# A change to a kernel

A Trainium2 kernel in raw Bass. Each change is traced through the code before it is run; then its result is given, and at the end why.

## The inputs

From the reference program:

~~~python
D_MODEL = 1024
BATCH = 1
SEQ = 256
DEPTH = 2
N_MIXERS = 2
N_HEADS = 16
HEAD_DIM = D_MODEL // N_HEADS
MOBA_BLOCK = 256
MOBA_TOPK = 3
Q_CHUNK = 128
POOL_WINDOWS = (2, 4, 8, 16)
N_POOL_GROUPS = len(POOL_WINDOWS)
POOL_GROUP_DIM = D_MODEL // N_POOL_GROUPS
D_FF = ((8 * D_MODEL // 3 + 127) // 128) * 128
N_ATTN_LAYERS = (DEPTH + N_MIXERS - 1) // N_MIXERS
N_POOL_LAYERS = DEPTH // N_MIXERS
EPS = 1e-6
NEG = -1e30
kernel_name = "hybrid_moba_pool_macaron"
_drawn_inputs = setup_inputs
def setup_inputs(seed: int = 0) -> dict:
    key = jax.random.key(seed)
    ks = jax.random.split(key, 11)
    f32 = jnp.float32
    x = jax.random.normal(ks[0], (BATCH, SEQ, D_MODEL), f32)
    ln_gains = 1.0 + 0.02 * jax.random.normal(ks[1], (DEPTH, 3, D_MODEL), f32)
    ffn_w_gate = jax.random.normal(ks[2], (DEPTH, 2, D_MODEL, D_FF), f32) * D_MODEL ** -0.5
    ffn_w_up = jax.random.normal(ks[3], (DEPTH, 2, D_MODEL, D_FF), f32) * D_MODEL ** -0.5
    ffn_w_down = jax.random.normal(ks[4], (DEPTH, 2, D_FF, D_MODEL), f32) * D_FF ** -0.5
    attn_w_qkv = jax.random.normal(ks[5], (N_ATTN_LAYERS, D_MODEL, 3 * D_MODEL), f32) * D_MODEL ** -0.5
    attn_w_o = jax.random.normal(ks[6], (N_ATTN_LAYERS, D_MODEL, D_MODEL), f32) * D_MODEL ** -0.5
    pool_w = jax.random.normal(ks[7], (N_POOL_LAYERS, N_POOL_GROUPS, POOL_GROUP_DIM, POOL_GROUP_DIM), f32) * POOL_GROUP_DIM ** -0.5
    pool_scale = 1.0 + 0.1 * jax.random.normal(ks[8], (N_POOL_LAYERS, D_MODEL), f32)
    final_gain = 1.0 + 0.02 * jax.random.normal(ks[9], (D_MODEL,), f32)
    return {"x": x, "ln_gains": ln_gains, "ffn_w_gate": ffn_w_gate, "ffn_w_up": ffn_w_up,
            "ffn_w_down": ffn_w_down, "attn_w_qkv": attn_w_qkv, "attn_w_o": attn_w_o,
            "pool_w": pool_w, "pool_scale": pool_scale, "final_gain": final_gain}
def setup_inputs(seed=0):
    import zlib
    import numpy as np
    out = dict(_drawn_inputs(seed))
    spreads = {}
    factors = {}
    for name, (base, spread) in spreads.items():
        noise = np.random.default_rng([zlib.crc32(name.encode()), seed]).standard_normal(out[name].shape)
        drawn = base * np.exp(spread * noise) if base else spread * noise
        out[name] = __import__('jax').numpy.asarray(drawn.astype(out[name].dtype))
    for name, factor in factors.items():
        out[name] = (out[name] * factor).astype(out[name].dtype)
    return out
~~~

## The kernel

This version passes the check below. Parts that the changes do not touch are left out, as marked.

~~~python
from contextlib import ExitStack
import concourse.bass as bass
from concourse import mybir
def build_trunk(nc, x_in, ln_gains, w_gate, w_up, w_down, w_qkv, w_o, pool_w, pool_scale, final_gain, out):
    f32 = mybir.dt.float32
    f32r = mybir.dt.float32r
    ALU = mybir.AluOpType
    ACT = mybir.ActivationFunctionType
    AX = mybir.AxisListType
    P = 128
    SEQ, D = x_in.shape[1], x_in.shape[2]
    F = w_gate.shape[3]
    DC = D // P
    FC = F // P
    TT = SEQ // P
    DB = DC // 2
    GW = 256
    GM = GW // P
    GROUPS = F // GW
    HD = 64
# ... lines 21 to 23 left out
    WINDOWS = (2, 4, 8, 16)
    NPG = len(WINDOWS)
    EPS = 1e-6
    NEG = -1e30
    ROWS = DC * GW
    RAW = 3
    SPL = 4
    EARLY = 6
    DOWN_CHUNKS = [min(DC, FC - c) for c in range(0, FC, DC)]
    assert F % GW == 0 and SEQ == 2 * P and GM * D == ROWS and D % (2 * P) == 0
    GU_TILES = 2 * GROUPS
    DOWN_TILES = DB * len(DOWN_CHUNKS)
    FFN_TILES = GU_TILES + DOWN_TILES
    ATT_TILES = 4 * QUADS
    COUNTS = 3 + 3 * NPG
    CONSTS = COUNTS + 1 + 5 + NPG * 3 * TT
    FFN0, ATT0, FFN1 = 0, FFN_TILES, FFN_TILES + ATT_TILES
    FFN2 = FFN1 + FFN_TILES
    POOL0 = FFN2 + FFN_TILES
    FFN3 = POOL0 + 1
    TILES = FFN3 + FFN_TILES
# ... lines 45 to 50 stand in the diff
    def down_bank(f, d):
        return (gu_half(f, GROUPS) + d) % 8
    def stats_bank(norm):
        return {0: 7, 1: 4, 2: 7, 3: 3, 4: 4, 5: 7, 6: 0}[norm]
    ctx = ExitStack()
    with ctx:
        def sb(name, shape, dt=f32):
            return ctx.enter_context(nc.sbuf_tensor(name, shape, dt))
        def sem(name):
            return ctx.enter_context(nc.semaphore(name))
        raw = sb("raw", [P, RAW, ROWS])
        w_hi = sb("w_hi", [P, SPL, ROWS], f32r)
        w_lo = sb("w_lo", [P, SPL, ROWS], f32r)
        x = sb("x", [P, DC, SEQ])
        xg = sb("xg", [P, DC, 2, SEQ], f32r)
        xg_hi, xg_lo = xg[:, :, 0, :], xg[:, :, 1, :]
        h_all = sb("h_all", [P, FC, 2, SEQ], f32r)
        o_hi, o_lo = h_all[:, 0:DC, 0, :], h_all[:, 0:DC, 1, :]
        gains_rows = sb("gains_rows", [64, P])
        gains = sb("gains", [P, 64])
        ident = sb("ident", [P, P])
        ones = sb("ones", [P, P])
        sq_sum = sb("sq_sum", [P, SEQ])
# ... lines 74 to 78 left out
        half_rstd = sb("half_rstd", [P, SEQ])
# ... lines 80 to 84 left out
        xn = scratch[:, :, :].rearrange("p c (m t) -> p (c m) t", m=GM)
# ... lines 86 to 90 left out
        sq = soft[:, :, :, :].rearrange("p a b c -> p (a b c)")[:, 0:DC * SEQ].rearrange("p (d t) -> p d t", d=DC)
# ... lines 92 to 98 left out
        psum = ctx.enter_context(nc.psum_tensor("psum", [P, 8, 2 * SEQ], f32))
        def bank(b):
            return psum[:, b, :]
        def acc_bank(b):
            return psum[:, b, :].rearrange("p (m t) -> p m t", m=2)
        def main_part(b, count):
            return psum[:, b:b + count, 0:SEQ]
        def corr_part(b, count):
            return psum[:, b:b + count, SEQ:2 * SEQ]
        def y_acc(d):
            return psum[:, 4 + d // 2, (d % 2) * SEQ:(d % 2 + 1) * SEQ]
        raw_loaded = [sem(f"raw_loaded{r}") for r in range(RAW)]
        consts_loaded = sem("consts_loaded")
# ... lines 112 to 117 stand in the diff
        hi_split = sem("hi_split")
        lo_split = sem("lo_split")
        tile_used = sem("tile_used")
        gate_corr = sem("gate_corr")
        gate_sum = sem("gate_sum")
# ... lines 123 to 130 left out
        y_corr = sem("y_corr")
        y_sum = sem("y_sum")
        y_scaled = sem("y_scaled")
        x_T = sem("x_T")
# ... lines 135 to 138 left out
        x_done = sem("x_done")
        xg_hi_done = sem("xg_hi_done")
        xg_lo_done = sem("xg_lo_done")
        sq_done = sem("sq_done")
        sq_added = sem("sq_added")
        sq_sum_done = sem("sq_sum_done")
        stats_done = sem("stats_done")
        inv_mean_done = sem("inv_mean_done")
# ... lines 147 to 150 left out
        gains_T = sem("gains_T")
# ... lines 152 to 166 left out
        xn_done = sem("xn_done")
        out_T = sem("out_T")
# ... lines 169 to 190 left out
        POOL_SCALE_COL = 6 * DC
        def gain(norm, d):
            return gains[:, GAIN_COL[norm] + d:GAIN_COL[norm] + d + 1]
# ... lines 194 to 197 left out
        def wait_y(eng, f, d):
            if d % 2 == 0:
                eng.wait_ge(y_done, DB * f + d // 2 + 1)
            else:
                eng.wait_ge(tile_used, down_tile(f, d // 2, len(DOWN_CHUNKS) - 1) + 1)
        def wait_pair(eng, norm, c):
            if norm == 0:
                if c < DB - 1:
                    eng.wait_ge(x_T, c + 1)
                else:
                    eng.wait_ge(x_T_last, 1)
            elif norm == 2:
                if c < DB - 1:
                    eng.wait_ge(wo_pair, c + 1)
                else:
                    eng.wait_ge(tile_used, FFN1)
            else:
                if c < DB - 1:
                    eng.wait_ge(pool_pair, c + 1)
                else:
                    eng.wait_ge(pooled, 1)
        block = ctx.enter_context(nc.Block())
# ... lines 220 to 226 stand in the diff
                if n >= RAW:
                    sp.wait_ge(lo_split, n - RAW + 1)
                dst = raw[:, n % RAW, 0:tile_size(n)]
                sp.dma_start(dst_shape(dst), src).then_inc(raw_loaded[n % RAW], 16)
            def cols(dst):
                return dst.rearrange("p (k f) -> p k f", f=GW)
            def rows(dst):
                return dst.rearrange("p (m d) -> p m d", m=GM)
            def ffn(f, layer, side):
                n0 = FFN_BASE[f]
                g, u, dn = gate_v[layer, side], up_v[layer, side], down_v[layer, side]
                for j in range(GROUPS):
# ... lines 239 to 244 stand in the diff
                    else:
                        load(n0 + 2 * j, cols, g[:, :, group])
                    load(n0 + 2 * j + 1, cols, u[:, :, group])
                for pair in range(DB):
                    for part, chunks in enumerate(DOWN_CHUNKS):
                        load(down_tile(f, pair, part), cols,
                             dn[:, DC * part:DC * part + chunks, pair * GW:(pair + 1) * GW])
            ffn(0, 0, 0)
            for j in range(QUADS):
                for s in range(3):
                    load(ATT0 + 3 * j + s, cols, qkv_v[0][:, :, s * D + j * GW:s * D + (j + 1) * GW])
# ... lines 256 to 266 left out
            sp.wait_ge(out_written, 16 * TT)
        @block.gpsimd
        def _(pool):
            built = [0]
            def step(ins):
                built[0] += 1
                ins.then_inc(consts_built, 1)
# ... lines 274 to 278 left out
            def late_consts():
# ... lines 280 to 293 left out
                pool.wait_ge(x_done, DC)
                for g, w in enumerate(WINDOWS):
                    for st in range(TT):
# ... lines 297 to 301 left out
                        step(pool.tensor_tensor(b[:, st * P:(st + 1) * P], b[:, st * P:(st + 1) * P],
                                                ident[:, :], ALU.subtract))
# ... lines 304 to 306 left out
        def _(pe):
            def weights(n):
                pe.wait_ge(lo_split, n + 1)
            def mm(out, stationary, moving, start=False, stop=False):
                return nc.tensor.matmul(out, stationary, moving, start=start, stop=stop, skip_group_check=True)
            def passes(out, hi, lo, rhi, rlo, start, stop):
                mm(out, hi, rhi, start=start)
                mm(out, hi, rlo)
                return mm(out, lo, rhi, stop=stop)
# ... lines 316 to 330 stand in the diff
                    n = n0 + 2 * j + side
                    b = gu_half(f, j) + GM * side
                    hi, lo = col_tile(w_hi, n), col_tile(w_lo, n)
                    for k in ks:
                        if j == 0 and side == 0:
                            pe.wait_ge(xg_lo_done, norm * DC + k + 1)
                        if n == FFN0:
                            if k < DC - 2:
                                pe.wait_ge(piece_lo, k // 2 + 1)
                            else:
                                pe.wait_ge(lo_split, 1)
                        for m in range(GM):
                            cols = slice(m * P, (m + 1) * P)
                            last = split_product(b + m, hi[:, k, cols], lo[:, k, cols], xg[:, k], k == 0, k == DC - 1)
                    if k == DC - 1:
                        last.then_inc(tile_used, 1)
                def gate_up(j):
                    for side, summed in enumerate((gate_sum, up_sum)):
# ... lines 349 to 354 stand in the diff
                        n = down_tile(f, pair, part)
                        weights(n)
                        hi, lo = col_tile(w_hi, n), col_tile(w_lo, n)
                        for e in range(2):
                            b = down_bank(f, 2 * pair + e)
                            for c in range(chunks):
                                k = DC * part + c
# ... lines 362 to 377 stand in the diff
                        pe.wait_ge(x_done, DC * norm + 4)
                    column_chunks(0, 0, range(EARLY))
                    column_chunks(0, 1, range(EARLY))
# ... lines 381 to 388 stand in the diff
                pe.wait_ge(up_sum, g0 + GROUPS - 1)
                down(0)
                down(1)
                pe.wait_ge(gate_sum, g0 + GROUPS)
                pe.wait_ge(up_sum, g0 + GROUPS)
# ... lines 394 to 402 stand in the diff
                    last = nc.tensor.transpose(y_acc(d)[:, t * P:(t + 1) * P], x_tok[:, t, d * P:(d + 1) * P],
                                               ident[:, :])
                if d % 2 and d < DC - 1:
                    last.then_inc(x_T, 1)
            last.then_inc(x_T_last, 1)
# ... lines 408 to 410 left out
            def column_product(n, b, norm=None, stats_norm=None):
                hi, lo = col_tile(w_hi, n), col_tile(w_lo, n)
                for k in range(DC):
# ... lines 414 to 417 left out
                    for m in range(GM):
                        cols = slice(m * P, (m + 1) * P)
                        last = passes(acc_bank(b)[:, m, :], hi[:, k, cols], lo[:, k, cols], xg_hi[:, k, :],
                                      xg_lo[:, k, :], start=(k == 0 and m == 0), stop=(k == DC - 1))
                last.then_inc(tile_used, 1)
            def row_product(n, src_hi, src_lo, first=False, final=False, halfway=None):
                hi, lo = row_tile(w_hi, n), row_tile(w_lo, n)
                for d in range(DC):
                    if halfway and d == DC // 2:
                        halfway()
                    for m in range(GM):
                        cols = slice(d * P, (d + 1) * P)
                        last = passes(y_acc(d), hi[:, m, cols], lo[:, m, cols], src_hi[:, m, :], src_lo[:, m, :],
                                      start=(first and m == 0 and d % 2 == 0), stop=(final and m == GM - 1))
                    if final and d % 2 and d < DC - 1:
                        last.then_inc(wo_pair, 1)
                last.then_inc(tile_used, 1)
            def qkv_tile(j, s, norm=None, stats_norm=None):
# ... lines 436 to 439 left out
                elif s == 0:
                    pe.wait_ge(x_done, DC + 6)
# ... lines 442 to 444 left out
                hi, lo = col_tile(w_hi, n), col_tile(w_lo, n)
                for t in range(TT):
                    toks = slice(t * P, (t + 1) * P)
                    for k in range(DC):
# ... lines 449 to 451 left out
                        last = mm(out, xg_lo[:, k, toks], hi[:, k, :], stop=(k == DC - 1))
                last.then_inc(tile_used, 1)
# ... lines 454 to 462 left out
            def scores(j, half):
# ... lines 464 to 466 left out
                for hh in heads:
                    H = QH * j + hh
# ... lines 469 to 472 left out
                for q, keys, cols in ((slice(0, P), slice(0, P), slice(0, P)),
                                      (slice(P, SEQ), slice(0, SEQ), slice(P, SC))):
                    for hh in heads:
                        last = mm(bank(head_bank(j, hh))[:, cols], q_sb[head_rows(hh), j % 2, half, q],
                                                k_sb[head_rows(hh), j % 2, half, keys], start=True, stop=True)
                last.then_inc(score_done, 2)
            def transposes(j, half):
                for hh in (2 * half, 2 * half + 1):
                    H = QH * j + hh
                    pe.wait_ge(prob_done, H + 1)
                    s = bank(head_bank(j, hh))
                    for b in range(3):
                        last = nc.tensor.transpose(s[:, b * P:(b + 1) * P], prob[:, H % 2, b * P:(b + 1) * P],
                                                   ident[:, :])
                    last.then_inc(probT_done, 1)
            def values(j, half):
# ... lines 489 to 494 left out
                for t, toks, cols in ((0, slice(0, SEQ), slice(0, SEQ)), (1, slice(P, SEQ), slice(SEQ, SC))):
                    for hh in heads:
                        last = nc.tensor.matmul(acc_bank(o_bank(j))[head_rows(hh), half, toks],
# ... lines 498 to 500 left out
                last.then_inc(pv_done, 2)
# ... lines 502 to 525 left out
            weights(POOL0)
            pe.wait_ge(x_done, 4 * DC + 4)
            whi = w_hi[:, POOL0 % SPL, :].rearrange("p (g m e) -> p g m e", g=NPG, m=GM)
            wlo = w_lo[:, POOL0 % SPL, :].rearrange("p (g m e) -> p g m e", g=NPG, m=GM)
            for g in range(NPG):
                pe.wait_ge(xg_lo_done, 4 * DC + GM * (g + 1))
                for t in range(TT):
                    toks = slice(t * P, (t + 1) * P)
                    for m in range(GM):
                        k = GM * g + m
                        out = psum[:, g, t * GW:(t + 1) * GW]
# ... lines 537 to 544 stand in the diff
                g, m = d // GM, d % GM
                if m == 0:
                    pe.wait_ge(pool_u_scaled, g + 1)
                reach = P + WINDOWS[g] - 1
                mm(y_acc(d)[:, 0:reach], pool_u[:, g, 0, m * P:(m + 1) * P], band[:, g, 0, 0:reach], start=(d % 2 == 0))
                last = mm(y_acc(d)[:, P:SEQ], pool_u[:, g, 1, m * P:(m + 1) * P], band[:, g, 1, P:SEQ], stop=True)
                if d % 2 and d < DC - 1:
# ... lines 552 to 564 stand in the diff
                if n >= TILES:
                    return
                act.wait_ge(raw_loaded[n % RAW], 16 * (n // RAW + 1))
                if n >= SPL:
                    act.wait_ge(tile_used, n - SPL + 1)
# ... lines 570 to 577 stand in the diff
                nc.scalar.activation(sq[:, pair, :], x[:, pair, :], ACT.Square).then_inc(sq_done, 1)
            def root(norm, r=rstd):
                act.wait_ge(inv_mean_done, norm + 1)
                nc.scalar.activation(r[:, :], r[:, :], ACT.Sqrt).then_inc(root_done, 1)
            def y_copy(f, d):
                wait_y(act, f, d)
                nc.scalar.activation(y_sb[:, d % 2, :], psum[:, down_bank(f, d), SEQ:2 * SEQ],
                                     ACT.Copy).then_inc(y_corr, 1)
            def gate_up(f):
                n0, g0 = FFN_BASE[f], f * GROUPS
                for j in range(GROUPS):
                    b = gu_half(f, j)
                    act.wait_ge(tile_used, n0 + 2 * j + 1)
                    nc.scalar.activation(g_sb, corr_part(b, GM), ACT.Copy).then_inc(gate_corr, 1)
# ... lines 592 to 594 left out
                    act.wait_ge(tile_used, n0 + 2 * j + 2)
                    nc.scalar.activation(u_sb, corr_part(b + GM, GM), ACT.Copy).then_inc(up_corr, 1)
                    split_hi(n0 + 2 * j + 1 + SPL)
                    act.wait_ge(h_done, g0 + j + 1)
                    nc.scalar.activation(h_all[:, GM * j:GM * (j + 1), 0, :], h_sb, ACT.Copy).then_inc(h_hi_done, 1)
            def finish_chunk(f, d):
                if f < 3:
                    round_chunk(NEXT_NORM[f], d)
                else:
                    act.wait_ge(x_done, DC * NEXT_NORM[f] + d + 1)
                    nc.scalar.activation(xn[:, d, :], x[:, d, :], ACT.Copy, scale=gain(6, d)).then_inc(xn_done, 1)
            def down(f):
                for pair in range(DB):
                    n = down_tile(f, pair, 0)
# ... lines 609 to 615 stand in the diff
                        split_hi(n + 2 + SPL)
# ... lines 617 to 623 stand in the diff
                    round_chunk(norm, 2 * c)
                    round_chunk(norm, 2 * c + 1)
                    square_x(norm, c)
            norms = ln_gains.rearrange("l s (c p) -> (l s c) p", p=P)
            nrows = norms.shape[0]
            act.dma_start(gains_rows[0:nrows, :], norms).then_inc(consts_loaded, 16)
            act.dma_start(gains_rows[nrows:nrows + DC, :],
                          pool_scale[0].rearrange("(c p) -> c p", p=P)).then_inc(consts_loaded, 16)
            act.dma_start(gains_rows[nrows + DC:nrows + 2 * DC, :],
                          final_gain.rearrange("(c p) -> c p", p=P)).then_inc(consts_loaded, 16)
# ... lines 634 to 636 left out
            act.wait_ge(gains_done, 1)
            for c in range(DB):
                round_chunk(0, 2 * c)
                round_chunk(0, 2 * c + 1)
                act.wait_ge(piece_loaded[c] if c < DB - 1 else raw_loaded[0], 16)
# ... lines 642 to 648 stand in the diff
            split_hi(3)
            root(0)
            gate_up(0)
            down(0)
# ... lines 653 to 660 left out
            def copy_probT(j, hh):
                H = QH * j + hh
                act.wait_ge(probT_done, H + 1)
                nc.scalar.activation(probT[:, H % 2, :], bank(head_bank(j, hh))[:, 0:SC],
                                     ACT.Copy).then_inc(probT_copied, 1)
            split_hi(ATT0 + SPL)
            split_hi(ATT0 + 1 + SPL)
            for j in range(QUADS):
# ... lines 669 to 675 left out
                split_hi(ATT0 + 3 * j + 4 + SPL)
                act.wait_ge(pv_done, QH * (j + 1))
                nc.scalar.activation(o_hi[:, GM * j:GM * (j + 1), :], acc_bank(o_bank(j)),
                                     ACT.Copy).then_inc(o_hi_done, 1)
            split_hi(ATT0 + ATT_TILES - 2 + SPL)
            mixer_boundary(2, FFN1)
            split_hi(ATT0 + ATT_TILES - 1 + SPL)
            root(2)
            gate_up(1)
            down(1)
            root(3)
# ... lines 687 to 693 stand in the diff
                for t in range(TT):
# ... lines 695 to 701 stand in the diff
            root(6, rstd_p)
            act.wait_ge(out_T, 1)
            act.wait_ge(rstd_done, 7)
            for t in range(TT):
                nc.scalar.activation(x_tok[:, t, 0:512], bank(4 + 2 * t), ACT.Copy,
                                     scale=rstd_p[:, t:t + 1]).then_inc(out_scaled_act, 1)
        @block.vector
        def _(dve):
            def split_lo(n):
                if n >= TILES:
                    return
                dve.wait_ge(hi_split, n + 1)
                size = tile_size(n)
                nc.vector.tensor_tensor(w_lo[:, n % SPL, 0:size], raw[:, n % RAW, 0:size],
# ... lines 716 to 733 stand in the diff
                steps[0] += 1
                ins.then_inc(newton, 1)
                dve.wait_ge(newton, steps[0])
            def inverse_mean(norm, cols=slice(0, SEQ + TT)):
                dve.wait_ge(stats_done, norm + 1)
                newton_step(nc.vector.tensor_scalar(mean[:, cols], psum[:, stats_bank(norm), cols], 1.0 / D, EPS,
                                                    ALU.mult, ALU.add))
                nc.vector.reciprocal(rstd[:, cols], mean[:, cols]).then_inc(inv_mean_done, 1)
            def refine_rstd(norm, cols=slice(0, SEQ + TT)):
                r, m, rr = rstd[:, cols], mean[:, cols], rms_sq[:, cols]
                dve.wait_ge(root_done, norm + 1)
                newton_step(nc.vector.tensor_tensor(rr, r, r, ALU.mult))
                newton_step(nc.vector.scalar_tensor_tensor(out=rr, in0=rr, scalar=-0.5, in1=m,
                                                           op0=ALU.mult, op1=ALU.mult))
                nc.vector.scalar_tensor_tensor(out=r, in0=rr, scalar=1.5, in1=r,
                                               op0=ALU.add, op1=ALU.mult).then_inc(rstd_done, 1)
                dve.wait_ge(rstd_done, norm + 1)
            rstd_m = rstd_t.unsqueeze(1).broadcast_to([P, GM, SEQ])
            def gate_up(f):
                n0, g0 = FFN_BASE[f], f * GROUPS
                nc.vector.tensor_scalar(half_rstd[:, :], rstd_t, 0.5, None, ALU.mult).then_inc(half_rstd_done, 1)
                for j in range(GROUPS):
                    b = gu_half(f, j)
                    dve.wait_ge(gate_corr, g0 + j + 1)
                    nc.vector.tensor_tensor(g_sb, main_part(b, GM), g_sb, ALU.add).then_inc(gate_sum, 1)
                    dve.wait_ge(gate_sum, g0 + j + 1)
                    nc.vector.tensor_tensor(g_sb, g_sb, rstd_m, ALU.mult).then_inc(gate_scaled, 1)
                    split_lo(n0 + 2 * j + SPL)
                    dve.wait_ge(up_corr, g0 + j + 1)
                    nc.vector.tensor_tensor(u_sb, main_part(b + GM, GM), u_sb, ALU.add).then_inc(up_sum, 1)
                    dve.wait_ge(up_sum, g0 + j + 1)
                    dve.wait_ge(silu_done, g0 + j + 1)
                    nc.vector.tensor_tensor(h_sb, s_sb, u_sb, ALU.mult).then_inc(h_done, 1)
                    split_lo(n0 + 2 * j + 1 + SPL)
                    dve.wait_ge(h_hi_done, g0 + j + 1)
                    nc.vector.tensor_tensor(h_all[:, GM * j:GM * (j + 1), 1, :], h_sb,
                                            h_all[:, GM * j:GM * (j + 1), 0, :].bitcast(f32),
                                            ALU.subtract).then_inc(h_lo_done, 1)
# ... lines 772 to 781 stand in the diff
                norm = NEXT_NORM[f]
                dve.wait_ge(half_rstd_done, f + 1)
# ... lines 784 to 790 stand in the diff
                        add_y(f, d)
                        if pair == DB - 1 and f < 3:
                            rest_chunk(norm, d)
                    if pair < DB - 1:
                        split_lo(n + 2 + SPL)
# ... lines 796 to 813 stand in the diff
                                                                     op0=ALU.mult, op1=ALU.add)
                        else:
                            ins = nc.vector.scalar_tensor_tensor(out=xs, in0=pair, scalar=scalar, in1=xs,
                                                                 op0=ALU.mult, op1=ALU.add)
                        ins.then_inc(x_done, 2)
# ... lines 819 to 841 stand in the diff
            refine_rstd(0)
            dve.wait_ge(consts_built, COUNTS)
            nc.vector.reciprocal(count[:, :, :], count[:, :, :]).then_inc(inv_cnt_done, 1)
            gate_up(0)
            down(0)
            inverse_mean(1)
            refine_rstd(1)
            def qkv_scale(j, s):
                dve.wait_ge(tile_used, ATT0 + 3 * j + s + 1)
                if s == 0:
                    ins = nc.vector.scalar_tensor_tensor(out=q_sb[:, j % 2], in0=acc_bank(0), scalar=HD ** -0.5,
                                                         in1=rstd_m, op0=ALU.mult, op1=ALU.mult)
                elif s == 1:
                    ins = nc.vector.tensor_tensor(k_sb[:, j % 2], acc_bank(1), rstd_m, ALU.mult)
                else:
                    for t in range(TT):
                        ins = nc.vector.tensor_scalar(v_sb[:, j % 2, t, :], psum[:, 2, t * GW:(t + 1) * GW],
                                                      rstd_p[:, t:t + 1], None, ALU.mult)
                ins.then_inc(qkv_scaled, 1)
            def bias_and_max(j, hh):
                H = QH * j + hh
# ... lines 863 to 865 left out
                nc.vector.scalar_tensor_tensor(out=score[:, b, :], in0=dist[:, :], scalar=-slope,
                                               in1=bank(head_bank(j, hh))[:, 0:SC], op0=ALU.mult,
                                               op1=ALU.add).then_inc(score_biased, 1)
# ... lines 869 to 872 left out
            def normalise(H):
# ... lines 874 to 878 left out
                nc.vector.tensor_scalar(prob[:, b, P:SC], prob[:, b, P:SC], row_inv[:, b, 1:2], None,
                                        ALU.mult).then_inc(prob_done, 1)
# ... lines 881 to 885 left out
            for j in range(QUADS):
# ... lines 887 to 901 left out
                nc.vector.tensor_tensor(o_lo[:, GM * j:GM * (j + 1), :], acc_bank(o_bank(j)),
                                        o_hi[:, GM * j:GM * (j + 1), :].bitcast(f32),
                                        ALU.subtract).then_inc(o_lo_done, 1)
            mixer_boundary(2, 1.0)
            split_lo(ATT0 + ATT_TILES - 2 + SPL)
            split_lo(ATT0 + ATT_TILES - 1 + SPL)
            inverse_mean(2)
            refine_rstd(2)
            gate_up(1)
            down(1)
            inverse_mean(3)
            refine_rstd(3)
            gate_up(2)
# ... lines 915 to 923 stand in the diff
            inverse_mean(6, slice(SEQ, SEQ + TT))
            refine_rstd(6, slice(SEQ, SEQ + TT))
            dve.wait_ge(out_T, 1)
            dve.wait_ge(rstd_done, 7)
            for t in range(TT):
                nc.vector.tensor_scalar(x_tok[:, t, 512:1024], bank(5 + 2 * t), rstd_p[:, t:t + 1], None,
                                        ALU.mult).then_inc(out_scaled_dve, 1)
# ... lines 931 to 947 left out
~~~

## The check

Each version is built for the chip and then run in the instruction-level simulator with its race detector on. The run must end, and the outputs must be finite and agree with the reference within bounds. A version can fail by a data race, a semaphore race, a deadlock, NaN or inf, wrong values, a read of memory that it has not written, or a refusal by the build. The simulator fills memory that was never written with NaN and refuses most reads of bytes that still belong to an earlier tile.

## Change 1, to the kernel above

~~~diff
--- before.py
+++ after.py
@@ -45,6 +45,7 @@
     FFN_BASE = (FFN0, FFN1, FFN2, FFN3)
     FFN_NORM = (0, 2, 3, 5)
     NEXT_NORM = (1, 3, 4, 6)
+    FOLDS = (0, 1, 2, 3, 5)
     FIRST_HALF = (0, 0, 1, 0)
     def gu_half(f, j):
         return 4 * ((j + FIRST_HALF[f]) % 2)
@@ -112,6 +113,8 @@
         x_loaded = [sem(f"x_loaded{c}") for c in range(2)]
         piece_loaded = [sem(f"piece_loaded{c}") for c in range(DB - 1)]
         piece_hi = sem("piece_hi")
+        half_hi = sem("half_hi")
+        half_lo = sem("half_lo")
         warm = sem("warm")
         piece_lo = sem("piece_lo")
         consts_built = sem("consts_built")
@@ -220,7 +223,7 @@
         @block.sync
         def _(sp):
             x_v = x_in[0].rearrange("(t p) d -> p t d", p=P)
-            for c in range(2):
+            def load_x(c):
                 half = slice(c * D // 2, (c + 1) * D // 2)
                 sp.dma_start(x_tok[:, :, half], x_v[:, :, half]).then_inc(x_loaded[c], 16)
             def load(n, dst_shape, src):
@@ -239,6 +242,8 @@
                     group = slice(j * GW, (j + 1) * GW)
                     if n0 + j == FFN0:
                         for c in range(DB):
+                            if c % 2 == 0:
+                                load_x(c // 2)
                             pair = slice(2 * c, 2 * c + 2)
                             sp.dma_start(cols(raw[:, 0, :])[:, pair, :], g[:, pair, group]) \
                               .then_inc(piece_loaded[c] if c < DB - 1 else raw_loaded[0], 16)
@@ -316,15 +321,30 @@
             def split_product(b, hi, lo, both, start, stop):
                 mm(psum[:, b, :], hi, both.rearrange("p s t -> p (s t)"), start=start)
                 return mm(psum[:, b, SEQ:2 * SEQ], lo, both[:, 0, :], stop=stop)
+            def token_squares(norm, c):
+                b = stats_bank(norm)
+                pe.wait_ge(sq_done, norm * DB + c + 1)
+                for t in range(TT):
+                    for d in (2 * c, 2 * c + 1):
+                        last = mm(psum[:, b, SEQ + t:SEQ + t + 1], sq[:, d, t * P:(t + 1) * P], ones[:, 0:1],
+                                  start=(d == 0 and t == 0), stop=(d == DC - 1))
+                if c == DB - 1:
+                    last.then_inc(stats_done, 1)
             def statistics(norm):
                 b = stats_bank(norm)
-                pe.wait_ge(sq_sum_done, norm + 1)
-                if norm not in (4, 6):
-                    mm(psum[:, b, 0:SEQ], ones[:, :], sq_sum[:, :], start=True, stop=True)
+                pe.wait_ge(sq_sum_done, FOLDS.index(norm) + 1)
+                mm(psum[:, b, 0:SEQ], ones[:, :], sq_sum[:, :], start=True, stop=True)
                 for t in range(TT):
                     last = mm(psum[:, b, SEQ + t:SEQ + t + 1], sq_sum[:, t * P:(t + 1) * P], ones[:, 0:1],
                               start=True, stop=True)
                 last.then_inc(stats_done, 1)
+            def out_transposes(d):
+                pe.wait_ge(xn_done, max(d + 1, 5))
+                for t in range(TT):
+                    last = nc.tensor.transpose(psum[:, 4 + 2 * t + d // 4, (d % 4) * P:(d % 4 + 1) * P],
+                                               xn[:, d, t * P:(t + 1) * P], ident[:, :])
+                if d == DC - 1:
+                    last.then_inc(out_T, 1)
             def ffn(f):
                 n0, norm, g0 = FFN_BASE[f], FFN_NORM[f], f * GROUPS
                 def column_chunks(j, side, ks):
@@ -349,6 +369,8 @@
                         weights(n0 + 2 * j + side)
                         if j >= 2:
                             pe.wait_ge(summed, g0 + j - 1)
+                        elif side == 1:
+                            pe.wait_ge(inv_mean_done, norm + 1)
                         column_chunks(j, side, range(DC))
                 def down(pair):
                     for part, chunks in enumerate(DOWN_CHUNKS):
@@ -362,16 +384,27 @@
                                 if pair == 0 and e == 0 and k % GM == 0:
                                     pe.wait_ge(h_lo_done, g0 + k // GM + 1)
                                 cols = slice(e * P, (e + 1) * P)
-                                last = split_product(b, hi[:, c, cols], lo[:, c, cols], h_all[:, k], k == 0, k == FC - 1)
+                                if f == 3 and pair == DB - 1:
+                                    last = passes(main_part(b, 1), hi[:, c, cols], lo[:, c, cols], h_all[:, k, 0, :],
+                                                  h_all[:, k, 1, :], k == 0, k == FC - 1)
+                                else:
+                                    last = split_product(b, hi[:, c, cols], lo[:, c, cols], h_all[:, k], k == 0,
+                                                         k == FC - 1)
                             if part == len(DOWN_CHUNKS) - 1 and e == 0:
                                 last.then_inc(y_done, 1)
                         last.then_inc(tile_used, 1)
+                        if f == 3 and pair == DB - 1 and part < len(DOWN_CHUNKS) - 1:
+                            for d in ((0, 1, 2, 3), (4, 5))[part]:
+                                out_transposes(d)
+                                if d % 2:
+                                    token_squares(6, d // 2)
                 if f == 0:
                     column_chunks(0, 0, range(DC))
+                    pe.wait_ge(half_lo, 1)
+                    column_chunks(0, 1, range(DC // 2))
                     weights(n0 + 1)
-                    column_chunks(0, 1, range(DC // 2))
+                    column_chunks(0, 1, range(DC // 2, DC))
                     statistics(norm)
-                    column_chunks(0, 1, range(DC // 2, DC))
                 else:
                     weights(n0 + 1)
                     if f == 2:
@@ -381,8 +414,6 @@
                     column_chunks(0, 0, range(EARLY, DC))
                     statistics(norm)
                     column_chunks(0, 1, range(EARLY, DC))
-                pe.wait_ge(stats_done, norm + 1)
-                pe.wait_ge(inv_mean_done, norm + 1)
                 for j in range(1, GROUPS):
                     gate_up(j)
                 pe.wait_ge(gate_sum, g0 + GROUPS - 1)
@@ -394,9 +425,10 @@
                 for pair in range(2, DB):
                     down(pair)
             pe.wait_ge(consts_built, 2)
-            pe.wait_ge(consts_loaded, 48)
-            nc.tensor.transpose(psum[:, 0, 0:64], gains_rows[:, :], ident[0:64, 0:64]).then_inc(gains_T, 1)
             for d in range(DC):
+                if d == DC // 2:
+                    pe.wait_ge(consts_loaded, 48)
+                    nc.tensor.transpose(psum[:, 0, 0:64], gains_rows[:, :], ident[0:64, 0:64]).then_inc(gains_T, 1)
                 if d % (DC // 2) == 0:
                     pe.wait_ge(x_loaded[d // (DC // 2)], 16)
                 for t in range(TT):
@@ -537,8 +569,13 @@
                         mm(out, xg_hi[:, k, toks], whi[:, g, m, :], start=(m == 0))
                         mm(out, xg_hi[:, k, toks], wlo[:, g, m, :])
                         last = mm(out, xg_lo[:, k, toks], whi[:, g, m, :], stop=(m == GM - 1))
-            last.then_inc(tile_used, 1)
-            statistics(4)
+                if g == NPG - 1:
+                    last.then_inc(tile_used, 1)
+                if g == 1:
+                    for c in range(DB - 1):
+                        token_squares(4, c)
+                if g == 2:
+                    token_squares(4, DB - 1)
             pe.wait_ge(inv_mean_done, 5)
             pe.wait_ge(consts_built, CONSTS)
             for d in range(DC):
@@ -552,13 +589,9 @@
                     last.then_inc(pool_pair, 1)
             last.then_inc(pooled, 1)
             ffn(3)
-            for d in range(DC):
-                pe.wait_ge(xn_done, d + 1)
-                for t in range(TT):
-                    last = nc.tensor.transpose(psum[:, 4 + 2 * t + d // 4, (d % 4) * P:(d % 4 + 1) * P],
-                                               xn[:, d, t * P:(t + 1) * P], ident[:, :])
-            last.then_inc(out_T, 1)
-            statistics(6)
+            out_transposes(DC - 2)
+            out_transposes(DC - 1)
+            token_squares(6, DB - 1)
         @block.scalar
         def _(act):
             def split_hi(n):
@@ -570,8 +603,13 @@
                 size = tile_size(n)
                 nc.scalar.activation(w_hi[:, n % SPL, 0:size], raw[:, n % RAW, 0:size], ACT.Copy).then_inc(hi_split, 1)
             def round_chunk(norm, d):
-                act.wait_ge(x_done, DC * norm + d + 1)
-                nc.scalar.activation(xg_hi[:, d, :], x[:, d, :], ACT.Copy, scale=gain(norm, d)).then_inc(xg_hi_done, 1)
+                if norm == 0:
+                    wait_pair(act, 0, d // 2)
+                    src = y_acc(d)
+                else:
+                    act.wait_ge(x_done, DC * norm + d + 1)
+                    src = x[:, d, :]
+                nc.scalar.activation(xg_hi[:, d, :], src, ACT.Copy, scale=gain(norm, d)).then_inc(xg_hi_done, 1)
             def square_x(norm, c):
                 act.wait_ge(x_done, DC * norm + 2 * c + 2)
                 pair = slice(2 * c, 2 * c + 2)
@@ -609,7 +647,8 @@
                     split_hi(n + SPL)
                     split_hi(n + 1 + SPL)
                     for d in (2 * pair, 2 * pair + 1):
-                        y_copy(f, d)
+                        if f < 3 or pair < DB - 1:
+                            y_copy(f, d)
                         if pair == DB - 1:
                             finish_chunk(f, d)
                     if pair < DB - 1:
@@ -617,7 +656,7 @@
                         finish_chunk(f, 2 * pair)
                         finish_chunk(f, 2 * pair + 1)
                     square_x(NEXT_NORM[f], pair)
-                    if pair == DB - 1:
+                    if pair == DB - 1 and f != 2:
                         split_hi(n + 2 + SPL)
             def mixer_boundary(norm, n):
                 for c in range(DB):
@@ -642,7 +681,11 @@
                 piece = slice(2 * c * GW, (2 * c + 2) * GW)
                 nc.scalar.activation(w_hi[:, 0, piece], raw[:, 0, piece],
                                      ACT.Copy).then_inc(piece_hi if c < DB - 1 else hi_split, 1)
-            split_hi(1)
+            act.wait_ge(raw_loaded[1], 16)
+            for half in range(2):
+                nc.scalar.activation(w_hi[:, 1, half * ROWS // 2:(half + 1) * ROWS // 2],
+                                     raw[:, 1, half * ROWS // 2:(half + 1) * ROWS // 2],
+                                     ACT.Copy).then_inc(half_hi if half == 0 else hi_split, 1)
             for c in range(DB):
                 square_x(0, c)
             split_hi(2)
@@ -687,7 +730,6 @@
             gate_up(2)
             down(2)
             root(4, rstd_p)
-            split_hi(POOL0 + SPL)
             act.wait_ge(rstd_done, 5)
             act.wait_ge(tile_used, POOL0 + 1)
             for g in range(NPG):
@@ -695,7 +737,9 @@
                     last = nc.scalar.activation(pool_u[:, g, t, :], psum[:, g, t * GW:(t + 1) * GW], ACT.Copy,
                                                 scale=rstd_p[:, t:t + 1])
                 last.then_inc(pool_u_scaled, 1)
+            split_hi(POOL0 - 1 + SPL)
             mixer_boundary(5, FFN3)
+            split_hi(POOL0 + SPL)
             root(5)
             gate_up(3)
             down(3)
@@ -716,18 +760,23 @@
                                         w_hi[:, n % SPL, 0:size].bitcast(f32), ALU.subtract).then_inc(lo_split, 1)
             def rest_chunk(norm, d):
                 dve.wait_ge(xg_hi_done, norm * DC + d + 1)
-                dve.wait_ge(x_done, norm * DC + d + 1)
-                nc.vector.scalar_tensor_tensor(out=xg_lo[:, d, :], in0=x[:, d, :], scalar=gain(norm, d),
+                if norm == 0:
+                    wait_pair(dve, 0, d // 2)
+                    src = y_acc(d)
+                else:
+                    dve.wait_ge(x_done, norm * DC + d + 1)
+                    src = x[:, d, :]
+                nc.vector.scalar_tensor_tensor(out=xg_lo[:, d, :], in0=src, scalar=gain(norm, d),
                                                in1=xg_hi[:, d, :].bitcast(f32),
                                                op0=ALU.mult, op1=ALU.subtract).then_inc(xg_lo_done, 1)
             def add_squares(norm, c):
                 dve.wait_ge(sq_done, norm * DB + c + 1)
                 if c > 1:
-                    dve.wait_ge(sq_added, norm * (DB - 1) + c - 1)
+                    dve.wait_ge(sq_added, FOLDS.index(norm) * (DB - 1) + c - 1)
                 nc.vector.tensor_tensor(sq[:, 0:2, :], sq[:, 0:2, :], sq[:, 2 * c:2 * c + 2, :],
                                         ALU.add).then_inc(sq_added, 1)
             def fold_squares(norm):
-                dve.wait_ge(sq_added, (norm + 1) * (DB - 1))
+                dve.wait_ge(sq_added, (FOLDS.index(norm) + 1) * (DB - 1))
                 nc.vector.tensor_tensor(sq_sum[:, :], sq[:, 0, :], sq[:, 1, :], ALU.add).then_inc(sq_sum_done, 1)
             steps = [0]
             def newton_step(ins):
@@ -772,10 +821,15 @@
             def add_y(f, d):
                 y = y_sb[:, d % 2, :]
                 done = DC * f + d + 1
-                dve.wait_ge(y_corr, done)
-                nc.vector.tensor_tensor(y, psum[:, down_bank(f, d), 0:SEQ], y, ALU.add).then_inc(y_sum, 1)
-                dve.wait_ge(y_sum, done)
-                nc.vector.tensor_tensor(y, y, half_rstd[:, :], ALU.mult).then_inc(y_scaled, 1)
+                if f == 3 and d >= DC - 2:
+                    wait_y(dve, f, d)
+                    nc.vector.tensor_tensor(y, psum[:, down_bank(f, d), 0:SEQ], half_rstd[:, :],
+                                            ALU.mult).then_inc(y_scaled, 1)
+                else:
+                    dve.wait_ge(y_corr, done)
+                    nc.vector.tensor_tensor(y, psum[:, down_bank(f, d), 0:SEQ], y, ALU.add).then_inc(y_sum, 1)
+                    dve.wait_ge(y_sum, done)
+                    nc.vector.tensor_tensor(y, y, half_rstd[:, :], ALU.mult).then_inc(y_scaled, 1)
                 dve.wait_ge(y_scaled, done)
                 nc.vector.tensor_tensor(x[:, d, :], x[:, d, :], y, ALU.add).then_inc(x_done, 1)
             def down(f):
@@ -784,7 +838,7 @@
                 for pair in range(DB):
                     n = down_tile(f, pair, 0)
                     split_lo(n + SPL)
-                    if pair > 1:
+                    if pair > 1 and norm in FOLDS:
                         add_squares(norm, pair - 1)
                     split_lo(n + 1 + SPL)
                     for d in (2 * pair, 2 * pair + 1):
@@ -796,18 +850,17 @@
                         if f < 3:
                             rest_chunk(norm, 2 * pair)
                             rest_chunk(norm, 2 * pair + 1)
-                add_squares(norm, DB - 1)
-                fold_squares(norm)
-                split_lo(n + 2 + SPL)
+                if norm in FOLDS:
+                    add_squares(norm, DB - 1)
+                    fold_squares(norm)
+                    split_lo(n + 2 + SPL)
             def mixer_boundary(norm, scalar, per_chunk=False):
                 for c in range(DB + 1):
                     if c < DB:
                         wait_pair(dve, norm, c)
                         pair = acc_bank(4 + c)
                         xs = x[:, 2 * c:2 * c + 2, :]
-                        if norm == 0:
-                            ins = nc.vector.tensor_copy(xs, pair)
-                        elif per_chunk:
+                        if per_chunk:
                             for e in range(2):
                                 ins = nc.vector.scalar_tensor_tensor(out=xs[:, e, :], in0=pair[:, e, :],
                                                                      scalar=scalar(2 * c + e), in1=xs[:, e, :],
@@ -819,23 +872,35 @@
                     if c:
                         rest_chunk(norm, 2 * c - 2)
                         rest_chunk(norm, 2 * c - 1)
-                    if c and norm == 0:
-                        piece = slice((2 * c - 2) * GW, 2 * c * GW)
-                        if c < DB:
-                            dve.wait_ge(piece_hi, c)
-                        else:
-                            dve.wait_ge(hi_split, 1)
-                        nc.vector.tensor_tensor(w_lo[:, 0, piece], raw[:, 0, piece], w_hi[:, 0, piece].bitcast(f32),
-                                                ALU.subtract).then_inc(piece_lo if c < DB else lo_split, 1)
-                if norm == 0:
-                    split_lo(1)
                 for c in range(1, DB):
                     add_squares(norm, c)
                 fold_squares(norm)
             dve.wait_ge(gains_T, 1)
             nc.vector.tensor_copy(gains[:, :], psum[:, 0, 0:64]).then_inc(gains_done, 1)
             dve.wait_ge(gains_done, 1)
-            mixer_boundary(0, None)
+            for c in range(DB):
+                rest_chunk(0, 2 * c)
+                rest_chunk(0, 2 * c + 1)
+                piece = slice(2 * c * GW, (2 * c + 2) * GW)
+                if c < DB - 1:
+                    dve.wait_ge(piece_hi, c + 1)
+                else:
+                    dve.wait_ge(hi_split, 1)
+                nc.vector.tensor_tensor(w_lo[:, 0, piece], raw[:, 0, piece], w_hi[:, 0, piece].bitcast(f32),
+                                        ALU.subtract).then_inc(piece_lo if c < DB - 1 else lo_split, 1)
+            for half in range(2):
+                if half == 0:
+                    dve.wait_ge(half_hi, 1)
+                else:
+                    dve.wait_ge(hi_split, 2)
+                part = slice(half * ROWS // 2, (half + 1) * ROWS // 2)
+                nc.vector.tensor_tensor(w_lo[:, 1, part], raw[:, 1, part], w_hi[:, 1, part].bitcast(f32),
+                                        ALU.subtract).then_inc(half_lo if half == 0 else lo_split, 1)
+                for c in (2 * half, 2 * half + 1):
+                    nc.vector.tensor_copy(x[:, 2 * c:2 * c + 2, :], acc_bank(4 + c)).then_inc(x_done, 2)
+            for c in range(1, DB):
+                add_squares(0, c)
+            fold_squares(0)
             split_lo(2)
             inverse_mean(0)
             split_lo(3)
@@ -915,9 +980,10 @@
             down(2)
             inverse_mean(4, slice(SEQ, SEQ + TT))
             refine_rstd(4, slice(SEQ, SEQ + TT))
+            mixer_boundary(5, lambda d: gains[:, POOL_SCALE_COL + d:POOL_SCALE_COL + d + 1], per_chunk=True)
+            split_lo(POOL0 - 1 + SPL)
+            inverse_mean(5)
             split_lo(POOL0 + SPL)
-            mixer_boundary(5, lambda d: gains[:, POOL_SCALE_COL + d:POOL_SCALE_COL + d + 1], per_chunk=True)
-            inverse_mean(5)
             refine_rstd(5)
             gate_up(3)
             down(3)
~~~

### Trace

1. The hunks in order.
 - FOLDS = (0,1,2,3,5).
 - Semaphores half_hi and half_lo.
 - The x load moves between the weight pieces.
 - token_squares (stats bank, columns SEQ+t); statistics counts through FOLDS; out_transposes (banks 4..7).
 - gate_up gains an inv_mean_done wait for side 1 of j=1.
 - The last down pair of f=3 uses passes, with transposes and squares between its parts.
 - f=0 starts tile 1 on half_lo; the waits after statistics go.
 - The gains transpose moves to d=4.
 - The pool loop interleaves token_squares(4).
 - The tail shrinks.
 - ACT: round_chunk(0) reads PSUM, y_copy is skipped for f=3 d=6,7, tile 1 splits in halves, and splits near POOL0 move.
 - DVE: matching rest_chunk, add_squares, add_y, down, startup and POOL0 splits.

2. Constants: D_FF=2816, FC=22, GROUPS=11, DC=8, DB=4, ROWS=2048, DOWN_CHUNKS=[8,8,6]. gu_half(3,11)=4, so down_bank(3,d) is 4,5,6,7,0,1,2,3. gu_half(2,11)=0, so down_bank(2,d)=d.

3. Startup loads. load_x(0) runs at c=0 and load_x(1) at c=2, each giving 16 on its own semaphore. PE waits x_loaded[0] at d=0 and x_loaded[1] at d=4. The gains transpose writes bank 0 at d=4. Column products of tile 0 also write bank 0, but behind `pe.wait_ge(xg_lo_done, ...)`, which follows DVE's copy of the gains. Closed.

4. Who writes what rest_chunk(0,d) reads? PE transposes fill bank 4+d//2; x_T reaches 1,2,3 after d=1,3,5, and x_T_last after d=7. Both readers call wait_pair. xg_hi is ordered by xg_hi_done. The copy to x follows, with x_done 2,4,6,8; square_x(0,c) waits 2c+2. ACT has ended all PSUM reads by then, since rest_chunk(0,7) waited xg_hi_done 8.

5. Do ACT and DVE share a bank? rest_chunk(0,2c) waits xg_hi_done 2c+1 while ACT may be on round_chunk(0,2c+1) in the other half of bank 4+c. Both only read, and disjoint columns. The Trainium skill's PSUM page says reads against reads on one bank and quadrant do collide on the chip. No line orders these two. No byte is altered, so a detector of conflicting accesses would have no write to report; one that counts read pairs per bank would. This stays open as the main risk.

6. Tile 1 halves: 0:1024 and 1024:2048 cover k 0..3 and 4..7. ACT increments half_hi, then hi_split to 2; DVE increments half_lo, then lo_split to 2. PE runs k 0..3 after half_lo 1 and k 4..7 after weights(1). Nothing in these waits points back to PE beyond its transposes, so no cycle. sq_added reaches 3, and fold_squares(0) waits 3.

7. Removed waits after statistics. Norm banks are 7, 7, 3, 7 for f=0..3. Group j=1 has side 0 in banks 4,5 (0,1 for f=2) and side 1 in 6,7 (2,3 for f=2). Only side 1 touches the stats bank, and it waits inv_mean_done norm+1, incremented after the PSUM read. For f=0, side 0 needs lo_split 3, issued by DVE after the x copies from banks 4..7. For f=1 and 3, xg_lo_done of chunk 7 follows the y_acc reads. Closed.

8. FOLDS arithmetic: norm 5 has index 4, so add_squares c=2 waits 13, c=3 waits 14, fold waits 15, and statistics(5) waits sq_sum_done 5. Five folds run in that order; these agree.

9. Pool stage. token_squares(4,0) starts bank 4, which held y for d=4 of f=2. Has y been read? PE passed weights(POOL0), lo_split POOL0+1. With three tiles per pair, POOL0 = n2+2+SPL, split at the end of DVE's pair 2, after add_y(2,4), itself after ACT's y_corr. Pair 3 uses banks 6,7. Safe. The start at d=0,t=0 clears the bank's bits; column SEQ+1 is then overwritten once and accumulated, eight products per column. c=3 waits sq_done 20, reachable without the pool's tile_used. tile_used rises after g=3, and its `last` is the pool product. The next square_x(5,c) needs x_done, which needs pool_pair or pooled, later on PE, so sq is not overwritten early.

10. Moved splits. ACT order: POOL0+1, POOL0+2 in pair 3, then POOL0+3 after pool_u, POOL0+4 after the boundary. DVE follows the same order: POOL0+3 after mixer_boundary, POOL0+4 after inverse_mean(5). ffn(3) needs only tiles POOL0+1 and POOL0+2 before statistics(5). Loads of POOL0+3 and POOL0+4 need lo_split POOL0+1 and POOL0+2, both met. inverse_mean(5) waits stats_done 6, which needs fold_squares(5), already issued. No cycle.

11. Last pair of f=3. Products go to banks 2 and 3, columns 0:SEQ, through passes. Each k adds hi*rhi, hi*rlo, lo*rhi, which is the same sum that main and correction halves gave. main_part(b,1) is [128,1,256] against a [128,256] moving operand: equal element counts, one bank. add_y waits wait_y and omits y_corr; ACT omits exactly those two copies, and no later wait counts them. y_scaled still reaches 32.

12. Transposes at part 0: xn_done at least 5 means x of chunks 0..4 is final, hence banks 4..7 and 0 have been read. token_squares(6,0) and (6,1) then write bank 0 and wait sq_done 25 and 26. Part 1 waits xn_done 6 and sq_done 27. ACT's pair 2 reaches these without pair 3. y for d=5 in bank 1 is untouched. The tail does d=6,7, out_T once, then token_squares(6,3) with stats_done 7. sq stays unfolded for norm 6, as add_squares is skipped.

13. Same-engine check on y_sb: add_y(3,6) writes y_sb[0] after DVE's own add for d=4 read it. That write after read is closed by DVE's own waits on y_sum and y_scaled for d=5, whose increments come after the d=4 add on DVE.

14. Weighing. Counts, banks and slots close. The riskiest new ordered write is token_squares(4,0) into bank 4, closed by weights(POOL0). The unclosed point is the pair of concurrent PSUM reads at startup, which changes no value. The forecast is a pass, with a PSUM bank conflict as the main alternative.

Verdict before the run: it passes the check (chance of passing: 66 in 100).

### Result

The version failed with a data race.

~~~text
PsumBankConflict: PSUM bank conflict (core 0): DVE READ(psum) and the earlier Activation READ(psum) both use PSUM bank 4, partitions 0-31, and nothing orders them: the earlier instruction is Activation instruction #7 and engine DVE is only synchronized with Activation instructions through #6.
Prior Instruction I-6208 : ACT Activation wait:S[x_T]>=1 out=[dt.float32r@xg_set+512:[[4096, 128], [1, 256]]] in=[dt.float32@psum_set+2304:[[4096, 128], [1, 256]], 0, dt.float32@gains_set+1:[[64, 128], [1, 1]], 0] func=ActivationFunctionType.Copy  update:S[xg_hi_done]++1
Current Instruction I-7370 : DVE TensorScalarPtr wait:S[x_T]>=1 out=[dt.float32r@xg_set+256:[[4096, 128], [1, 256]]] in=[dt.float32@psum_set+2048:[[4096, 128], [1, 256]], dt.float32@gains_set:[[64, 128], [1, 1]], dt.float32@xg_set:[[4096, 128], [1, 256]]] op0=AluOpType.mult reverse0=False op1=AluOpType.subtract reverse1=False apply_transpose=False is_tensor_scalar_addr=False is_scalar_tensor_tensor=True is_tensor_tensor_scan=False negate_second_output=False  update:S[xg_lo_done]++1
~~~

## Trying a fix

Step 5 found this. DVE's `rest_chunk(0, 0)` reads bank 4 at `psum_set+2048` with ACT known only through #6, while ACT's `round_chunk(0, 1)` is #7 and reads the same bank at `psum_set+2304`. DVE must wait for both `xg_hi_done` increments of a pair before it reads that pair's bank.

~~~diff
--- before.py
+++ after.py
@@ -763,4 +763,5 @@
                 if norm == 0:
                     wait_pair(dve, 0, d // 2)
+                    dve.wait_ge(xg_hi_done, 2 * (d // 2) + 2)
                     src = y_acc(d)
                 else:
~~~

DVE now enters bank 4+c only after ACT's two reads of it, for all four pairs. ACT's next reads are in the next bank, and the later copies to x follow count 8. ACT needs nothing from DVE between the two chunks but the gains, so no cycle arises. The remaining risk is a hidden fault in the reordered end of f=3, the pool stage or a left-out alias; the printed counts there agree. Chance of passing: 82 in 100.

The patched version passed the check.

The run confirms that the added wait closes the reported conflict and that no other fault shows in the simulator; the patched version was not run on a chip. It cures the fault. For odd `d` the added wait repeats the one already met, so only even chunks wait longer. What is given up is the overlap of DVE's rest of an even chunk with ACT's round of the odd one. Both engines still read PSUM directly.

## Why change 1 failed

The Trainium skill's PSUM page decides the case: two engines that access one bank and quadrant at the same time collide, reads against reads and disjoint columns included.

Before the change, `mixer_boundary(0, None)` had DVE alone copy each pair out of PSUM. ACT's `round_chunk` waited for `x_done` and read `x` in SBUF.

The page measures on trn2 a collision error and mostly wrong data for colliding readers. On a chip the failing version risks both whenever the reads overlap. No chip run of this kernel is shown.

The trace in hindsight. Step 5 found the exact pair, but left it open as a risk instead of calling it the failure: "No byte is altered, so a detector of conflicting accesses would have no write to report". It allowed that a detector counting read pairs per bank would report it, and did not decide between the two. The skill page that the step itself cites includes reads against reads, and the step had shown that nothing orders them. That was enough to forecast a failure.

Step 14 repeats the error with "changes no value". The same page says colliding readers mostly get wrong data, so the bank conflict belonged first in the ranking.

Step 4 holds on who fills the banks and on the later copies to `x`. Step 13 holds in its conclusion on the write of `add_y(3, 6)` against the earlier read for `d` = 4, which DVE's waits on `y_sum` and `y_scaled` for `d` = 5 close. `add_y` also reads `y` after writing it, and what closes that is `dve.wait_ge(y_scaled, done)`.

The rest of the weighing, "Counts, banks and slots close", agrees with the pass of the patched version once the pair from step 5 is set apart.

To carry over. When a change moves two engines' reads from SBUF to PSUM, check each pair of reads by bank and quadrant rather than by column. Each access by one engine must be ordered, before or after, against each access by the other to the same bank and quadrant, reads included.
